# A change to a kernel

A Trainium2 kernel in raw Bass. Each change is traced through the code before it is run; then its result is given, and at the end why.

## The inputs

From the reference program:

~~~python
D_MODEL = 1024
BATCH = 1
SEQ = 512
DEPTH = 2
N_EVEN = (DEPTH + 1) // 2
N_ODD = DEPTH // 2
ALPHA = (2 * DEPTH) ** 0.25
BETA = (8 * DEPTH) ** -0.25
LN_EPS = 1e-5
SC_WIDTH = D_MODEL
SC_KERNEL = 3
SSM_INNER = D_MODEL
SSM_HEADDIM = 64
SSM_HEADS = SSM_INNER // SSM_HEADDIM
SSM_GROUPS = 2
SSM_STATE = 128
SSM_CONV = 4
SSM_CHUNK = 128
SSM_XBC = SSM_INNER + 2 * SSM_GROUPS * SSM_STATE
MIX0_IN = 3 * SC_WIDTH + SSM_INNER + SSM_XBC + SSM_HEADS
MIX0_OUT = SC_WIDTH + SSM_INNER
FOX_HEADS = 16
FOX_HEADDIM = D_MODEL // FOX_HEADS
FOX_WIDTH = FOX_HEADS * FOX_HEADDIM
FOX_IN = 3 * FOX_WIDTH + FOX_HEADS
FOX_BLOCK = 128
D_FF = 2816
FFN_KERNEL = 3
N_MIXERS = 2
N_ATTN_LAYERS = (DEPTH + N_MIXERS - 1) // N_MIXERS
N_GMLP_LAYERS = DEPTH // N_MIXERS
HEAD_DIM = 64
N_HEADS = D_MODEL // HEAD_DIM
N_KV_HEADS = N_HEADS // 4
KV_GROUP = N_HEADS // N_KV_HEADS
Q_WIDTH = N_HEADS * HEAD_DIM
KV_WIDTH = N_KV_HEADS * HEAD_DIM
QKV_WIDTH = Q_WIDTH + 2 * KV_WIDTH
GRID_W = 64
def setup_inputs(seed=0):
    out = dict(first_inputs(seed))
    for name, value in second_inputs(seed + 1).items():
        if name != "x":
            out[name + "_2"] = value
    return out
def setup_inputs(seed=0):
    import zlib
    import numpy as np
    out = dict(_drawn_inputs(seed))
    spreads = {}
    factors = {'ssm_conv_b': 8.0,
     'ssm_d': 3.624,
     'ssm_norm_g': 8.0,
     'ffn_conv_b': 8.0,
     'norm1_g_2': 3.237,
     'attn_q_norm_g_2': 8.0,
     'attn_k_norm_g_2': 8.0,
     'gmlp_b_in_2': 8.0,
     'gmlp_ln_g_2': 5.559,
     'gmlp_ln_b_2': 44.852,
     'gmlp_b_s_2': 5.918}
    for name, (base, spread) in spreads.items():
        noise = np.random.default_rng([zlib.crc32(name.encode()), seed]).standard_normal(out[name].shape)
        drawn = base * np.exp(spread * noise) if base else spread * noise
        out[name] = __import__('jax').numpy.asarray(drawn.astype(out[name].dtype))
    for name, factor in factors.items():
        out[name] = (out[name] * factor).astype(out[name].dtype)
    return out
~~~

## The kernel

This version passes the check below. Parts that the changes do not touch are left out, as marked.

~~~python
from contextlib import ExitStack
import numpy as np
import concourse.bass as bass
from concourse import mybir
F32 = mybir.dt.float32
F32R = mybir.dt.float32r
ALU = mybir.AluOpType
ACT = mybir.ActivationFunctionType
AX = mybir.AxisListType
P = 128
T = 512
NT = T // P
D = 1024
KD = D // P
HALF = 512
UNIT = 1024
RING = 4
# ... lines 18 to 20 left out
HD = 64
# ... lines 22 to 37 left out
LAG = 2
# ... lines 39 to 44 left out
U0 = {}
_n = 0
for _name, _k in UNITS:
    U0[_name] = _n
# ... lines 49 to 53 left out
PAIRS = dict(JIT)
# ... lines 55 to 59 left out
K_BUILDS, Q_FIRST, Q1_STEPS = 4, 2, 20
# ... lines 61 to 98 left out
def build(nc, a, out):
    with ExitStack() as ctx:
        build_in(ctx, nc, a, out)
def build_in(ctx, nc, a, out):
# ... lines 103 to 139 left out
    ident, tri, ones, cmask = (consts[:, i] for i in range(4))
# ... lines 141 to 159 left out
    ps = ctx.enter_context(nc.psum_tensor("ps", [P, 8, 512], F32))
# ... lines 161 to 207 left out
    qr = arena("qr", [P, NT, 16, HD], 40)
    kr = arena("kr", [P, NT, 4, 2, HD], 56)
# ... lines 210 to 213 left out
    gcs = arena("gcs", [P, 2, NT, 2, HD], 80)
    sqb = actmem("sqb", [P, NT, T], 0)
    qn = actmem("qn", [P, T], 8)
    ra = actmem("ra", [P, T], 10)
    rb = actmem("rb", [P, T], 12)
    hsum = actmem("hsum", [P, 3, NT, 8], 14)
# ... lines 220 to 235 left out
    raw_in = [sem(f"raw_in{i}") for i in range(RING)]
# ... lines 237 to 267 left out
    at_s, at_max, at_exp, at_rinv, at_tp, at_pt_a, at_pt_d, at_pv, at_r, at_o = (
# ... lines 269 to 271 left out
    q_sq, q_sum, q_std, q_step, v_ev, q1_copied, q1_sq, q1_step, bd_tp, bd_ev_a, bd_ev_d, qkg_in, q_tab = (
        sem(n) for n in ("q_sq", "q_sum", "q_std", "q_step", "v_ev", "q1_copied", "q1_sq", "q1_step", "build_tp",
# ... lines 274 to 304 left out
    for b, items in enumerate(blocks):
# ... lines 306 to 310 left out
        assert r <= P
    assert len(blocks) == NTAB
# ... lines 313 to 322 left out
    w_qkv, w_o = kview(a["attn_w_qkv_2"][0]), kview(a["attn_w_o_2"][0])
# ... lines 324 to 327 left out
    def run(eng, n, body):
        q, r = divmod(n, RING)
        if q > 1:
            with eng.Fori(0, q) as i:
                for j in range(RING):
                    body(i * RING + j, j)
        else:
            for j in range(q * RING):
# ... lines 336 to 347 stand in the diff
        v = sp.snap(x)
        sp.lower_val(v * 4)
        return v
# ... lines 351 to 354 left out
    def t_dst(s):
        return raw[:, s].rearrange("p (k n) -> p k n", k=2)
    def t_src(sp, w, pair, c0):
        return w[:, bass.ds(sp_value(sp, pair * 2), 2), c0:c0 + HALF]
    def sp_load(sp, start, e, j, src, dst):
        u = start + e
        s = (start + j) % RING
        if not isinstance(u, int):
            sp.wait_ge(w_lo, e + (start - RING + 1))
        elif u >= RING:
            sp.wait_ge(w_lo, u - RING + 1)
        sp.dma_start(dst, src).then_inc(raw_in[s], 16)
    def sp_params(sp):
# ... lines 368 to 370 left out
        for i, name in enumerate(("ssm_dt_bias", "ssm_a_log", "ssm_d", "fox_b_f")):
            sp.dma_start(small[:, i], a[name].to_broadcast([P, 16])).then_inc(small_in, 16)
        sp.dma_start(wf_raw[:], w_in0[:, :, DT_COL:DT_COL + 16]).then_inc(small_in, 16)
    def load_x(eng, t, h, arrived):
        c = slice(h * HALF, (h + 1) * HALF)
        eng.dma_start(xres[:, t:t + 2, c], a["x"][0].rearrange("(t p) d -> p t d", p=P)[:, t:t + 2, c]).then_inc(arrived, 16)
    def sp_f(sp, name, w, c0, n=None, off=0):
        start, n = U0[name] + off, n or NUNITS[name]
        if start == 0:
            sp.dma_start(consts[:, 0], a["consts"][:, 0]).then_inc(ident_in, 16)
            load_x(sp, 0, 0, xa_in)
            for e in range(RING):
                sp_load(sp, 0, e, e, f_src(sp, w, c0, e), f_dst(e))
# ... lines 384 to 388 left out
        run(sp, n, lambda e, j: sp_load(sp, start, e, j, f_src(sp, w, c0, e), f_dst((start + j) % RING)))
    def sp_pairs(sp, name, w, c_even, c_odd, n):
        start = U0[name]
        def body(i):
            for j in range(RING):
                c0 = (c_even, c_odd)[j % 2] + (j // 2) * P
                s = (start + j) % RING
                at_col = sp_value(sp, i * (2 * P) + c0)
                sp.wait_ge(w_lo, i * RING + (start + j - RING + 1))
# ... lines 398 to 406 stand in the diff
        for h in range(2):
            g0 = 24 * h + 16
            sp.dma_start(gate_rows[2 * L + h].rearrange("(k p) -> p k", p=P), modc[:, L, g0:g0 + KD],
# ... lines 410 to 412 left out
    def _(sp):
        sp_f(sp, "xbc", w_in0, XBC_COL)
        sp_t(sp, "z", w_in0, 4, [ZCOL, ZCOL + HALF])
        sp_pairs(sp, "scp", w_in0, SC_C, SC_H, 16)
        sp_f(sp, "scb", w_in0, SC_B)
        sp_t(sp, "out0", w_out0, 8, [0, HALF])
        sp_pairs(sp, "up0", w_up[0], D_FF, 0, 44)
        sp_t(sp, "dn0", w_dn[0], 11, [0, HALF])
        sp_gate_rows(sp, 0)
        sp_f(sp, "fqk", w_fox, 0)
        sp_t(sp, "fv", w_fox, 4, [2 * D, 2 * D + HALF])
        sp_t(sp, "fo", w_fo, 4, [0, HALF])
# ... lines 425 to 431 stand in the diff
        start = U0["gv"]
        with sp.Fori(0, 6) as h:
            for j in range(4):
                s = (start + j) % RING
                at_col = sp_value(sp, h * HALF + GM_HALF)
                sp.wait_ge(w_lo, h * 4 + (start + j - RING + 1))
                sp.dma_start(t_dst(s), w_gin[:, 2 * j:2 * j + 2, bass.ds(at_col, HALF)]).then_inc(raw_in[s], 16)
        sp_f(sp, "gu", w_gin, 0)
        sp_t(sp, "go", w_gout, 12, [0, HALF])
        sp_f(sp, "mu1", w_mi[1], 0)
        sp_t(sp, "md1", w_mo[1], 16, [0, HALF])
        y_out = out[0].rearrange("(t p) d -> p t d", p=P)
        sp.wait_ge(res_add, 60)
        sp.dma_start(y_out[:, :, 0:HALF], xres[:, :, 0:HALF]).then_inc(out_in, 16)
        for t in range(NT):
            sp.wait_ge(res_add, 60 + t + 1)
            sp.dma_start(y_out[:, t, HALF:], xres[:, t, HALF:]).then_inc(out_in, 16)
        sp.wait_ge(out_in, 16 * (NT + 1))
    @block.gpsimd
    def _(pool):
# ... lines 452 to 454 left out
        def rope_q1():
            n = 0
            def step(ins):
                nonlocal n
                ins.then_inc(q1_step, 1)
                n += 1
            heads8 = lambda x: x.rearrange("p (h d) -> p h d", d=HD)
            pair = lambda x: x.rearrange("p (h d e) -> p h d e", d=HD // 2, e=2)
            for t in range(NT):
                pool.wait_ge(q1_copied, t + 1)
                pool.tensor_tensor(sqb[:, t], q1raw[:, t], q1raw[:, t], ALU.mult).then_inc(q1_sq, 1)
            pool.wait_ge(q_sum, 15)
            for t in range(NT):
                tabs = gcs[:, 0, t, 1].rearrange("p (d e) -> p d e", e=2)
# ... lines 469 to 494 left out
    def act_whi(act, start, e, j):
        u, s = start + e, (start + j) % RING
        if isinstance(u, int) and u >= LAST:
            return
        wait_raw(act, start, e, j)
        if not isinstance(u, int):
            act.wait_ge(unit_done, e + (start - RING + 1))
        elif u >= RING:
            act.wait_ge(unit_done, u - RING + 1)
        act.activation(whi[:, s], raw[:, s], ACT.Copy).then_inc(w_hi, 1)
    AHEAD = 3
# ... lines 506 to 527 left out
    def act_xbc(act):
        S = U0["xbc"]
# ... lines 530 to 560 left out
        S, n = U0[name], NUNITS[name]
        run(act, n, lambda e, j: act_whi(act, S + AHEAD, e, j))
    def act_z(act):
        S = U0["z"]
        def silu(h):
            act.wait_ge(unit_done, S + 4 * h + 4)
            for t in range(NT):
                act.activation(zs[:, t, h * HALF:(h + 1) * HALF], ps[:, 4 * (1 - h) + t], ACT.Silu).then_inc(z_done, 1)
# ... lines 569 to 581 left out
    def act_mix(act):
        S = U0["scp"]
# ... lines 584 to 592 left out
    def act_ssd_at(act, v):
        if v in TOK_AT:
            for g in range(4 * v, 4 * v + 4, 2):
                t, r = divmod(g, 3)
                act.wait_ge(tok_tp, g + 1)
                if r < 2:
                    act.activation(xs_tok[:, t, r * HALF:(r + 1) * HALF], ps[:, g % 4], ACT.Copy).then_inc(tok_ev_a, 1)
# ... lines 600 to 626 left out
    def act_out0_head(act, split, step):
# ... lines 628 to 631 left out
        act.activation(mv[:], sumsq[:], ACT.Sqrt, scale=1.0 / HALF, bias=eps_ln[:, 0:1]).then_inc(gt_std, 1)
# ... lines 633 to 638 left out
    def act_first_splits(act, src):
        for m in range(2):
            act.activation(ahi[:, m], src[:, 2 * m:2 * m + 2], ACT.Copy).then_inc(a_hi, 1)
    def act_jit(act, name, src, after_h0=None, last=False, head=None):
        H, S, A = PAIRS[name], U0[name], A0[name]
        def split(m0, e, j, k0):
            k = k0 + e
            x = src[:, 2 * k:2 * k + 2] if isinstance(k, int) else src[:, bass.ds(e * 2 + 2 * k0, 2)]
            act.activation(ahi[:, (m0 + j) % 2], x, ACT.Copy).then_inc(a_hi, 1)
        def step(m0, k0, e, j, whi_too=True):
            if whi_too:
                act_whi(act, S + m0 + 1, e, j)
            act.wait_ge(unit_done, e + (S + m0 - 1))
            split(m0, e, j, k0)
# ... lines 653 to 659 left out
        run(act, H - first, lambda e, j: step(first, first, e, j))
        for e in range(3):
            step(H + e, e, 0, 0)
        if after_h0:
            after_h0()
        n = H - 3 - (1 if last else 0)
        if n:
            run(act, n, lambda e, j: step(H + 3, 3, e, j))
        if last:
            step(2 * H - 1, H - 1, 0, 0, whi_too=False)
    def act_next_whi(act, name, k):
        act_whi(act, END[name] + k, 0, 0)
    def act_sqrt_table(act, n):
        act.activation(warm[:, n:n + 1], eps_ln[:, 0:1], ACT.Sqrt)
    def load_gb(act, dst, g_ap, b_ap):
        act.dma_start(dst[:, 0], g_ap.to_broadcast([P, D])).then_inc(gb_in, 16)
        act.dma_start(dst[:, 1], b_ap.to_broadcast([P, D])).then_inc(gb_in, 16)
# ... lines 677 to 687 left out
    def act_ffn(act, L):
        S, FA, FD = U0[f"up{L}"], 66 * L, 110 * L
        for lo, hi, ada in FFN_PARTS:
            if lo == 10:
                act_first_splits(act, hid_ff)
            with act.Fori(lo, hi) as i:
                for b in range(2):
                    pr = i * 2 + b
                    act_whi(act, S + AHEAD, i * RING + 2 * b, 2 * b)
# ... lines 697 to 714 left out
    def act_fox_qk(act):
        S = U0["fqk"]
# ... lines 717 to 729 left out
    def act_attn(act, A, ptb, causal, hook=None, build=None):
        B, G = 64 * A, 32 * A
        def p_out(w):
# ... lines 733 to 739 left out
            act.activation(ptb[:, z, 0:N], ps[:, TBANK, 0:N], ACT.Copy).then_inc(at_pt_a, 1)
# ... lines 741 to 763 left out
    def act_rms_tail(act, s, r, name, early):
# ... lines 765 to 767 left out
        for t in range(NT):
# ... lines 769 to 772 left out
            act.activation(junk[:, HALF:], xres[:, t, HALF:], ACT.Square, accum_out=sumsq[:, t, 1:2]).then_inc(sq_done, 1)
            act.wait_ge(sq_done, 8 * s + t + 1)
            act_rms_std(act, s, t, 1.0 / D, mv[:, t, 1:2])
    def act_double_tail(act, r, name):
        def square(t):
# ... lines 778 to 782 left out
            act_rms_std(act, 0, t, 1.0 / D, eps_ln[:, 1:2])
        def norm(t, h):
            c = slice(h * HALF, (h + 1) * HALF)
# ... lines 786 to 802 left out
            norm(t, 1)
    def act_qkv(act):
        S = U0["qkv"]
# ... lines 806 to 831 stand in the diff
    def act_q1_std(act):
        act.wait_ge(q_sum, 14)
        act.activation(hsum[:, 1], hsum[:, 0], ACT.Sqrt, scale=1.0 / HD, bias=eps_ln[:, 1:2]).then_inc(q_std, 1)
    def act_build_at(act, g):
        p = g // 4 + 1
        if g % 4 == 0 and Q_FIRST <= p < 8:
            act.wait_ge(bd_tp, K_BUILDS + p + 1)
            act.activation(qT[:, p], ps[:, RBANK], ACT.Copy, scale=HD ** -0.5).then_inc(bd_ev_a, 1)
    def act_gate(act, s):
        act.wait_ge(gate_out, 64)
        act.dma_start(gate[:], gate_rows[s:s + 1].to_broadcast([P, D])).then_inc(gate_in, 16)
    def act_mlp(act, L):
        S = U0[f"mu{L}"]
        def unit(e, j):
            act_whi(act, S + AHEAD, e, j)
# ... lines 847 to 859 left out
    def act_gv(act):
        S = U0["gv"]
        def load_bias(hh):
            if hh >= 2:
                act.wait_ge(gv_add, 4 * (hh - 1))
            c0 = GM_HALF + hh * HALF
            act.dma_start(bb[:, hh % 2], a["gmlp_b_in_2"][:, c0:c0 + HALF].to_broadcast([P, HALF])
                          ).then_inc(bb_in[hh % 2], 16)
# ... lines 868 to 871 left out
        for e in range(25):
# ... lines 873 to 882 left out
            if e and e % 4 == 0:
                hh = e // 4 - 1
                for t in range(NT):
                    act.wait_ge(gv_add, 4 * hh + t + 1)
# ... lines 887 to 892 left out
    def act_gu(act):
        S = U0["gu"]
# ... lines 895 to 911 left out
    def gate_head(s):
        def head(act, split, step):
# ... lines 914 to 923 left out
            act.wait_ge(unit_done, U0[("o", "md0", "go", "md1")[s]])
# ... lines 925 to 927 left out
    def _(act):
        act_params(act)
        for u in range(AHEAD + 1):
            act_whi(act, u, 0, 0)
# ... lines 932 to 942 left out
        act.dma_start(wf_raw[:], w_fox[:, :, 3 * D:3 * D + 16]).then_inc(small_in, 16)
# ... lines 944 to 949 left out
        act.activation(ident_r[:], ident, ACT.Copy).then_inc(mask_ready, 1)
# ... lines 951 to 957 left out
        act_jit(act, "dn1", hid_ff, head=ffn_head(1))
        act_double_tail(act, 3, "dn1")
        norm_scale = lambda s: (lambda k: nscale[:, s, k:k + 1])
        norm_shift = lambda s: (lambda k: modc[:, s // 2, 24 * (s % 2) + k:24 * (s % 2) + k + 1])
        act_xt(act, 4, norm_scale(0), norm_shift(0))
# ... lines 963 to 968 stand in the diff
                act.wait_ge(at_o, 12)
                act_first_splits(act, oT2)
        act_attn(act, 1, ptb2, False, hook=beside, build=lambda g: act_build_at(act, g))
        for s, (name, src) in enumerate((("o", oT2), ("md0", hid_mlp), ("go", vg), ("md1", hid_mlp))):
# ... lines 973 to 982 left out
            if name == "md1":
                act_jit(act, name, src, last=True, head=gate_head(s))
            else:
                act_jit(act, name, src, after_h0=lambda: squares(0), head=gate_head(s))
# ... lines 987 to 1006 left out
    def dve_xbc(dve):
        with dve.Fori(0, 3) as i:
            for j in range(4):
                c, src = cv0[:, j % 2], ps[:, bank_f(j)]
                dve.wait_ge(xbc_aff, i * 4 + (j + 1))
                for k in range(3):
# ... lines 1013 to 1015 left out
                    dve.scalar_tensor_tensor(c[:, d:], src[:, :T - d], col("ssmw", i * 4 + (12 * (2 - k) + j)), c[:, d:],
                                             ALU.mult, ALU.add).then_inc(xbc_conv, 1)
    def dve_soft(dve, s_dve, s_act, base_mm, bias, positive, dst):
        n = [0]
        def step(ins):
            ins.then_inc(s_dve, 1)
            n[0] += 1
            dve.wait_ge(s_dve, n[0])
# ... lines 1024 to 1056 left out
    def dve_mix(dve):
        S = U0["scp"]
# ... lines 1059 to 1072 left out
    def dve_ssd_at(dve, v):
        if v in TOK_AT:
            for g in range(4 * v + 1, 4 * v + 4, 2):
                t, r = divmod(g, 3)
                dve.wait_ge(tok_tp, g + 1)
                if r < 2:
                    dve.tensor_copy(xs_tok[:, t, r * HALF:(r + 1) * HALF], ps[:, g % 4]).then_inc(tok_ev_d, 1)
# ... lines 1080 to 1101 left out
        if v in CB_AT:
            c = CB_AT.index(v)
            dve.wait_ge(ssd_cb, c + 1)
            dve.tensor_tensor(cbm[:], ps[:, 0, 0:256].rearrange("p (g t) -> p g t", g=2),
                              tri.unsqueeze(1).to_broadcast([P, 2, P]), ALU.mult).then_inc(ssd_cbm, 1)
# ... lines 1107 to 1111 left out
            for g in range(2):
                m = mbuf[:, 8 * g:8 * g + 8]
                dve.wait_ge(ssd_e, 2 * c + g + 1)
                dve.tensor_tensor(m, m, cbm[:, g].unsqueeze(1).to_broadcast([P, 8, P]), ALU.mult).then_inc(ssd_m, 1)
        if v in OFF_IN_AT[1:]:
            c = OFF_IN_AT.index(v)
            dve.wait_ge(ssd_y, 4 * c)
            dve.tensor_tensor(xs_tok[:, c], xs_tok[:, c], y_off[:], ALU.add).then_inc(ssd_y, 1)
# ... lines 1120 to 1122 left out
        if v in Y_AT:
# ... lines 1124 to 1126 left out
            if c < NT - 1:
# ... lines 1128 to 1130 left out
                else:
                    dve.wait_ge(ssd_prev, 2 * c)
                    dve.tensor_tensor(prev[:], st, prev[:], ALU.add).then_inc(ssd_prev, 1)
            dve.wait_ge(ssd_y, 4 * c + 1)
            dve.tensor_tensor(y, ps[:, 0:2].rearrange("p b n -> p (b n)"), y, ALU.add).then_inc(ssd_y, 1)
# ... lines 1136 to 1147 left out
    def dve_first_splits(dve, name, src):
        for m in range(2):
            dve.wait_ge(a_hi, A0[name] + m + 1)
            dve.tensor_tensor(alo[:, m], src[:, 2 * m:2 * m + 2], ahi[:, m].bitcast(F32), ALU.subtract).then_inc(a_lo, 1)
    def dve_jit(dve, name, src, after_h0, head=None, head_at=2, done=0):
        H, A = PAIRS[name], A0[name]
        def step(m0, k0, e, j):
            dve.wait_ge(a_hi, e + (A + m0 + 1))
            x = src[:, 2 * (k0 + e):2 * (k0 + e) + 2] if isinstance(e, int) else src[:, bass.ds(e * 2 + 2 * k0, 2)]
            s = (m0 + j) % 2
            dve.tensor_tensor(alo[:, s], x, ahi[:, s].bitcast(F32), ALU.subtract).then_inc(a_lo, 1)
# ... lines 1159 to 1169 left out
    def wait_tile(eng, r, name, t):
        if t < NT - 1:
            eng.wait_ge(tile_done, 3 * r + t + 1)
        else:
            eng.wait_ge(unit_done, END[name])
    def dve_ln_tile(dve, r, h, t):
        x = xres[:, t, h * HALF:(h + 1) * HALF]
        n = 8 * r + 4 * h + t + 1
        dve.scalar_tensor_tensor(x, x, ALPHA, ps[:, 4 * h + t], ALU.mult, ALU.add).then_inc(res_add, 1)
        dve.wait_ge(res_add, n)
        dve.bn_stats(stats[:, t, h], x).then_inc(stat_done, 1)
    def dve_ln_half0(dve, r, name):
        dve.wait_ge(unit_done, U0[name] + PAIRS[name])
# ... lines 1183 to 1232 left out
    def dve_resid(dve, r, k):
        def scale(t):
            dve.tensor_tensor(xres[:, t], nrm[:, t], gb[:, 0], ALU.mult).then_inc(res_mul, 1)
        def shift(t):
            dve.wait_ge(res_mul, 4 * r + t + 1)
            dve.tensor_tensor(xres[:, t], xres[:, t], gb[:, 1], ALU.add).then_inc(res_done, 1)
# ... lines 1239 to 1253 left out
    def dve_ffn(dve, L):
        FA, FD = 66 * L, 110 * L
        accf = acc[:].rearrange("p m n -> p (m n)")
        for lo, hi, ada in FFN_PARTS:
            if lo == 10:
                dve_first_splits(dve, f"dn{L}", hid_ff)
            with dve.Fori(lo, hi) as i:
                for b in range(2):
                    pr = i * 2 + b
                    for z, (x, half, w) in enumerate(((gt, 2 * b, "g"), (ut, 2 * b + 1, "u"))):
                        dve.wait_ge(ff_act, i * 6 + (FA + 3 * b + 1 + z))
                        for k in range(2):
# ... lines 1266 to 1268 left out
                            dve.scalar_tensor_tensor(x[:, b, d:], ps[:, bank_f(half), :T - d], col(f"cw{L}_{1 - k}{w}", pr),
                                                     x[:, b, d:], ALU.mult, ALU.add).then_inc(ff_dve, 1)
# ... lines 1271 to 1285 left out
    def dve_mod(dve, L):
        for b in range(12):
            dve.wait_ge(mod_tp, 12 * L + b + 1)
            dve.tensor_reduce(modc[:, L, 4 * b:4 * b + 4], ps[:, 4 + b % 4].rearrange("p (m n) -> p m n", n=P), AX.X,
                              ALU.add).then_inc(mod_sum, 1)
# ... lines 1291 to 1313 left out
    def dve_fv(dve):
        S = U0["fv"]
        for h in range(2):
            dve.wait_ge(unit_done, S + 4 * h + 4)
            for t in range(NT):
                dve.tensor_copy(vtok[:, t, h * HALF:(h + 1) * HALF], ps[:, 4 * h + t]).then_inc(fv_ev, 1)
    def dve_attn(dve, A, oT, ptb, causal, hook=None):
        B, G = 64 * A, 32 * A
        def pv_out(pr):
            dve.wait_ge(at_r, 8 * A + pr + 1)
            dve.tensor_copy(rinv_t[:], ps[:, RBANK]).then_inc(at_rc, 1)
            dve.wait_ge(at_pv, G + 4 * pr + 4)
            dve.wait_ge(at_rc, 8 * A + pr + 1)
            dve.tensor_tensor(oT[:, pr], ps[:, OBANK], rinv_t[:], ALU.mult).then_inc(at_o, 1)
        for g in range(32 + LAG):
            if hook:
                hook(g)
            if g < 32:
                N = (QT[g % 4] + 1) * P if causal else T
                dve.wait_ge(at_s, G + g + 1)
# ... lines 1334 to 1336 left out
            if w >= 0:
# ... lines 1338 to 1342 left out
                dve.tensor_copy(ptb[:, z + 1, 0:N], ps[:, TBANK + 1, 0:N]).then_inc(at_pt_d, 1)
            if g % 4 == 1 and g > 4:
# ... lines 1345 to 1347 left out
                if pr:
                    dve.wait_ge(at_r, 8 * A + pr)
                dve.wait_ge(at_rv, 8 * A + pr + 1)
                dve.tensor_copy(rdup[:].rearrange("p i (b d) -> p (i b) d", d=HD),
                                rowst[:, 2, 8 * pr:8 * pr + 8].unsqueeze(2).to_broadcast([P, 8, HD])).then_inc(at_rinv, 1)
# ... lines 1353 to 1355 left out
    def dve_gated_tile(dve, s, h, t):
# ... lines 1357 to 1359 left out
        dve.tensor_tensor(xres[:, t, c], part, xres[:, t, c], ALU.add).then_inc(res_add, 1)
    def dve_gated_half0(dve, s, name):
        dve.wait_ge(unit_done, U0[name] + PAIRS[name])
# ... lines 1363 to 1365 left out
    def dve_rms_tail(dve, s, name):
# ... lines 1367 to 1370 left out
        def norm(t, h):
            c = slice(h * HALF, (h + 1) * HALF)
            dve.tensor_scalar(nrm[:, t, c], xres[:, t, c], rstd[:, t:t + 1], None, ALU.mult).then_inc(nrm_done, 1)
        dve.wait_ge(sq_done, 8 * (s + 1))
        dve.tensor_scalar(mv[:, :, 1], sumsq[:, :, 0], 1.0 / D, EPS, ALU.mult, ALU.add).then_inc(half_sq, 1)
# ... lines 1376 to 1391 left out
    def dve_qkv(dve):
# ... lines 1393 to 1395 left out
        for z in range(2):
            g2 = qkg[:, z].rearrange("p (d e) -> p d e", e=2)
            dve.tensor_tensor(gcs[:, z, :, 0], cs[:, :, 0], qkg[:, z].unsqueeze(1).to_broadcast([P, NT, HD]), ALU.mult
                              ).then_inc(q_tab, 1)
            for e in range(2):
                sin = lambda x: x.rearrange("p t (d e) -> p t d e", e=2)[:, :, :, e]
# ... lines 1402 to 1409 stand in the diff
                dve.tensor_reduce(hsum[:, 0, t, 0:nh], sqb[:, t, 0:w].rearrange("p (h d) -> p h d", d=HD), AX.X, ALU.add
                                  ).then_inc(q_sum, 1)
# ... lines 1412 to 1444 stand in the diff
            dve.wait_ge(q1_sq, t + 1)
            dve.tensor_reduce(hsum[:, 0, t], sqb[:, t].rearrange("p (h d) -> p h d", d=HD), AX.X, ALU.add
                              ).then_inc(q_sum, 1)
    def dve_q1_rstd(dve):
        dve.wait_ge(q_std, 3)
        dve.reciprocal(hsum[:, 2], hsum[:, 1]).then_inc(q_sum, 1)
    def dve_mlp(dve, L):
# ... lines 1452 to 1455 left out
        run(dve, 28, unit)
# ... lines 1457 to 1459 left out
    def dve_gm(dve):
        S = U0["gv"]
        part = lambda x: x.rearrange("p (c n) -> p c n", n=P)
        for hh in range(6):
            dve.wait_ge(unit_done, S + 4 * hh + 4)
            dve.wait_ge(bb_in[hh % 2], 16 * (hh // 2 + 1))
            for t in range(NT):
                dve.tensor_tensor(vg_part(t, 4 * hh, 4 * hh + 4), part(ps[:, 4 * ((hh + 1) % 2) + t]), part(bb[:, hh % 2]),
                                  ALU.add).then_inc(gv_add, 1)
            for t in range(NT):
                dve.wait_ge(gv_gelu, 4 * hh + t + 1)
                dve.bn_stats(stats[:, t, hh], vg_part(t, 4 * hh, 4 * hh + 4)).then_inc(gv_stat, 1)
# ... lines 1472 to 1483 left out
        for cc in range(NGM):
            b = cc % 2
            for r0, r1, g in gm_pieces(cc):
                dve.scalar_tensor_tensor(gk[r0:r1, b], rs_b[r0:r1, g], col("glnb", cc)[r0:r1], bs_b[r0:r1, g],
                                         ALU.mult, ALU.add).then_inc(gm_k, 1)
# ... lines 1489 to 1491 left out
            dve.scalar_tensor_tensor(gz[:, b].rearrange("p (n q) -> p n q", q=P),
                                     ps[:, cc % 4].rearrange("p (n q) -> p n q", q=P), col("glng", cc),
                                     gk[:, b].unsqueeze(1).to_broadcast([P, NT, P]), ALU.mult, ALU.add).then_inc(gm_z, 1)
# ... lines 1495 to 1562 left out
        for s, (name, src) in enumerate((("o", oT2), ("md0", hid_mlp), ("go", vg), ("md1", hid_mlp))):
# ... lines 1564 to 1621 left out
        S, n = U0[name], NUNITS[name]
# ... lines 1623 to 1699 left out
    def pe_t_x(pe, name, halves, free):
        S = U0[name]
# ... lines 1702 to 1730 left out
    def pe_t_jit(pe, name, free, mid=None, head=None, q=None):
        H, S, A = PAIRS[name], U0[name], A0[name]
        for h in range(2):
            for s, v in free(h):
                pe.wait_ge(s, v)
            def unit(m0, e, j, first):
                pe.wait_ge(a_lo, e + (A + m0 + 1))
# ... lines 1738 to 1762 left out
    def pe_z(pe):
        S = U0["z"]
# ... lines 1765 to 1773 left out
    def pe_mix(pe):
        S = U0["scp"]
# ... lines 1776 to 1787 left out
    def pe_ssd_at(pe, v):
# ... lines 1789 to 1832 left out
        if v in Y_AT:
            c = Y_AT.index(v)
            pe.wait_ge(ssd_x, 2 * c + 2)
            for h in range(HEADS):
                if h % 8 == 0:
                    pe.wait_ge(ssd_m, 2 * c + h // 8 + 1)
                ins = pe.matmul(ps[:, h // 8, (h % 8) * HD:(h % 8 + 1) * HD], mbuf[:, h], xdt[:, h * HD:(h + 1) * HD],
                                start=True, stop=True)
            if c < NT - 1:
                if c:
                    pe.wait_ge(ssd_y, 4 * c)
                for g in range(2):
                    ins = pe.matmul(ps[:, 2 + g], b_tok[:, c, g * P:(g + 1) * P], xdd[:, g * HALF:(g + 1) * HALF],
                                    start=True, stop=True)
            ins.then_inc(ssd_mm, 1)
    def pe_gate_tp(pe, k0):
# ... lines 1849 to 1851 left out
        for k in range(k0, k0 + 4):
            if k >= 4:
                pe.wait_ge(gt_ev, k - 3)
            for t in range(NT):
                ins = pe.transpose(ps[:, 4 + k % 4, t * P:(t + 1) * P], xs_tok[:, t, k * P:(k + 1) * P], ident)
# ... lines 1857 to 1864 left out
    def pe_cum(pe):
        pe.wait_ge(fl_dve, 12)
        for t in range(NT):
            for i in range(t + 1):
# ... lines 1869 to 1875 stand in the diff
            pe.wait_ge(at_pt_a, G + g + 1)
            pe.wait_ge(at_pt_d, G + g + 1)
            if i == 0 and pr:
                pe.wait_ge(at_o, 8 * A + pr)
            if causal:
                i = QT[i]
            last = i if causal else NT - 1
            for c in range(last + 1):
                for b in range(2):
                    ins = pe.matmul(ps[64 * b:64 * b + 64, OBANK, i * P:(i + 1) * P], v_of(2 * pr + b, c),
                                    ptb[:, (2 * g + b) % TSLOTS, c * P:(c + 1) * P], start=c == 0, stop=c == last)
            ins.then_inc(at_pv, 1)
        def spread(pr):
            pe.wait_ge(at_rinv, 8 * A + pr + 1)
            if build:
                pe.wait_ge(bd_ev_a, K_BUILDS + min(pr + 1, 8 - Q_FIRST))
            for i in range(NT):
                q = QT[i] if causal else i
# ... lines 1894 to 1904 stand in the diff
                    if w:
                        pe.wait_ge(at_pt_d if b else at_pt_a, G + w)
                    for c in range(QT[w % 4] + 1 if causal else NT):
                        ins = pe.transpose(ps[:, TBANK + b, c * P:(c + 1) * P],
                                           pbuf[:, (2 * w + b) % PSLOTS, c * P:(c + 1) * P], ident)
                    ins.then_inc(at_tp, 1)
            if w >= 1:
                weigh(w - 1)
                if w % 4 == 0:
                    spread(w // 4 - 1)
            if build:
                build(g)
    def scores_fox(pe, g):
# ... lines 1918 to 1920 left out
            h, bank = 2 * (g // 4) + b, 2 * (g % 2) + b
            pe.matmul(ps[:, bank, 0:N], qh[:, h, i * P:N], kh[:, h, 0:N], start=True, stop=False)
            ins = pe.matmul(ps[:, bank, i * P:N], ident_r[:], cmask_r[:], start=False, stop=True)
# ... lines 1924 to 1934 stand in the diff
            for b in range(2):
                r, n = slice(64 * b, 64 * b + 64), slice(256 * c, 256 * c + 256)
                ins = pe.matmul(ps[:, 2 * (g % 2) + b, n], qT[r, p, i * P:(i + 1) * P], kT[r, p // 2, n],
                                start=True, stop=True)
        return ins
    def pe_qkv(pe):
        S = U0["qkv"]
        def units(h, js):
            for j in js:
                pe_t_unit(pe, S + 4 * h, j, j, 4 * ((h + 1) % 2), xhi[:, 2 * j:2 * j + 2], xlo[:, 2 * j:2 * j + 2], j == 0,
                          blocks=None if h else 32 + 2 * j)
        pe.wait_ge(res_add, 32)
        for j in range(4):
            units(0, [j])
            if j == 0:
                for k in range(4, KD):
# ... lines 1951 to 1970 stand in the diff
        ins.then_inc(bd_tp, 1)
    def pe_build_at(pe, g):
        p = g // 4 + 1
# ... lines 1974 to 1979 stand in the diff
    def pe_mod(pe, L):
        pe.wait_ge(ada_acc, 32 * (L + 1))
        pe.wait_ge(ff_dve, 110 * (L + 1))
        for b in range(12):
            if b >= 4:
                pe.wait_ge(mod_sum, 12 * L + b - 3)
            for i in range(4):
                ins = pe.transpose(ps[:, 4 + b % 4, i * P:(i + 1) * P], acc[:, 4 * b + i], ident)
            ins.then_inc(mod_tp, 1)
    def pe_gm(pe):
        S, SU = U0["gv"], U0["gu"]
# ... lines 1991 to 2003 left out
        for j in range(4):
# ... lines 2005 to 2008 left out
            if j == 1:
                pe.wait_ge(xt_ev, 48)
                pe.wait_ge(ws_in, 16)
                for g in range(GM_GROUPS):
                    ins = pe.transpose(ps[:, g // 4, (g % 4) * P:(g % 4 + 1) * P], wsraw[:, g], ident)
# ... lines 2014 to 2041 left out
    def _(pe):
# ... lines 2043 to 2059 left out
        pe_attn(pe, 0, ptb1, True, scores_fox, lambda h, c: vtok[:, c, h * HD:(h + 1) * HD])
        pe_t_jit(pe, "fo", q=3, free=lambda h: ((at_exp, 64),) if h == 0 else ((at_pt_a, 32), (at_pt_d, 32), (at_o, 8)))
        pe_f(pe, "up1", lambda i, j: (ff_dve, i * 10 + (110 + 5 * (j // 2) - 10 + 2 + 2 * (j % 2))), q=3,
             first=((res_add, 24),))
        pe_t_jit(pe, "dn1", q=4, free=lambda h: ((xt_ev, 24),) if h == 0 else ((mod_done, 2),),
# ... lines 2065 to 2071 stand in the diff
        pe_gm(pe)
        pe_t_jit(pe, "go", q=7, free=lambda h: ((gm_z, NGM),) if h == 0 else ((gu_ev, NGM),))
        pe_f(pe, "mu1", lambda i, j: (mlp_done, i * 4 + (j + 29)), q=7, first=((res_add, 56),))
        pe_t_jit(pe, "md1", free=lambda h: ((xt_ev, 56),) if h == 0 else ((mlp_done, 64),))
def kernel(**inputs):
# ... lines 2077 to 2085 left out
    out = nc.dram_tensor("out", (1, T, D), F32, kind="ExternalOutput").ap()
    build(nc, aps, out)
    r = run_bass_kernel_spmd(nc, [arrays], core_ids=[0])
    return r.results[0]["out"]
~~~

## The check

Each version is built for the chip and then run in the instruction-level simulator with its race detector on. The run must end, and the outputs must be finite and agree with the reference within bounds. A version can fail by a data race, a semaphore race, a deadlock, NaN or inf, wrong values, a read of memory that it has not written, or a refusal by the build. The simulator fills memory that was never written with NaN and refuses most reads of bytes that still belong to an earlier tile. The race detector takes semaphore waits and drains, with what follows from them, as order. Queue order serves between TensorE's matmuls and transposes, except in the row-tile case below; on another engine it does not order a compute instruction's write after an earlier compute instruction's read, whatever the distance. It also counts as data races, when nothing orders them, two engines on one PSUM bank and 32-partition quadrant, reads included; two matmuls from different row tiles of one tiling mode into one bank and quadrant; and two Pool instructions in which different Q7 cores both read or both write the same 16 partitions, the cores being counted from each operand's start partition. A wait on an engine's compute instruction covers its earlier compute instructions. Most reads of SBUF or PSUM bytes last written under another tensor's name are refused, padding included.

## Change 1, to the kernel above

~~~diff
--- before.py
+++ after.py
@@ -336,12 +336,14 @@
                 body(j, j)
         for j in range(r):
             body(q * RING + j, j)
+    def loads_until(u):
+        return u // RING + 1 + min(max((u - U0["qkv"]) // RING + 1, 0), 2)
     def wait_raw(eng, start, e, j):
         s = (start + j) % RING
         if isinstance(e, int):
-            eng.wait_ge(raw_in[s], 16 * ((start + e) // RING + 1))
+            eng.wait_ge(raw_in[s], 16 * loads_until(start + e))
         else:
-            eng.wait_ge(raw_in[s], (e - j) * 4 + 16 * ((start + j) // RING + 1))
+            eng.wait_ge(raw_in[s], (e - j) * 4 + 16 * loads_until(start + j))
     def sp_value(sp, x):
         if isinstance(x, int):
             return x
@@ -398,9 +400,16 @@
                 sp.dma_start(f_dst(s), w[:, :, bass.ds(at_col, P)]).then_inc(raw_in[s], 16)
         with sp.Fori(0, n // RING) as i:
             body(i)
-    def sp_t(sp, name, w, pairs, cols):
+    def sp_qkv_mixed(sp, h):
+        w = w_qkv.rearrange("p c (b m) -> p c b m", m=HALF)
+        for e in range(4):
+            u = U0["qkv"] + 4 * h + e
+            for k in range(2):
+                sp_load(sp, u, 0, 0, w[:, 2 * e + k, 0::2, 256 * h:256 * h + 256],
+                        t_dst(u % RING)[:, k].rearrange("p (b m) -> p b m", b=2))
+    def sp_t(sp, name, w, pairs, cols, off=0):
         for h, c0 in enumerate(cols):
-            start = U0[name] + h * pairs
+            start = U0[name] + h * pairs + off
             run(sp, pairs, lambda e, j: sp_load(sp, start, e, j, t_src(sp, w, e, c0), t_dst((start + j) % RING)))
     def sp_gate_rows(sp, L):
         sp.wait_ge(mod_done, L + 1)
@@ -425,7 +434,9 @@
         sp_pairs(sp, "up1", w_up[1], D_FF, 0, 44)
         sp_t(sp, "dn1", w_dn[1], 11, [0, HALF])
         sp_gate_rows(sp, 1)
-        sp_t(sp, "qkv", w_qkv, 4, [D, 0, HALF])
+        for h in range(2):
+            sp_qkv_mixed(sp, h)
+        sp_t(sp, "qkv", w_qkv, 4, [HALF], off=8)
         sp_t(sp, "o", w_o, 4, [0, HALF])
         sp_f(sp, "mu0", w_mi[0], 0)
         sp_t(sp, "md0", w_mo[0], 16, [0, HALF])
@@ -806,26 +817,26 @@
         act.dma_start(cs[:], a["cs"].rearrange("(t p) a d -> p t a d", p=P)).then_inc(qkg_in, 16)
         act.dma_start(qkg[:, 0], a["attn_q_norm_g_2"].to_broadcast([P, HD])).then_inc(qkg_in, 16)
         act.dma_start(qkg[:, 1], a["attn_k_norm_g_2"].to_broadcast([P, HD])).then_inc(qkg_in, 16)
-        for e in range(13):
-            if e < 12:
-                act_whi(act, S + AHEAD, e, e % 4)
+        for e in range(12):
+            act_whi(act, S + AHEAD, e, e % 4)
             if e in (4, 8):
                 hh = e // 4 - 1
-                b0, nh = (4, 4) if hh == 0 else (0, 8)
+                b0, nh = (4, 8) if hh == 0 else (0, 4)
                 act.wait_ge(unit_done, S + e)
                 if hh:
                     act.wait_ge(q_sum, 5)
                 for t in range(NT):
                     act.activation(sqb[:, t, 0:nh * HD], ps[:, b0 + t, 0:nh * HD], ACT.Square).then_inc(q_sq, 1)
-                if hh == 0:
+                if hh:
                     for t in range(NT):
                         act.activation(v2[:, t], ps[:, b0 + t, 256:512], ACT.Copy).then_inc(v_ev, 1)
                 act.wait_ge(q_sum, 5 * hh + 4)
                 act.activation(hsum[:, 1, :, 0:nh], hsum[:, 0, :, 0:nh], ACT.Sqrt, scale=1.0 / HD,
                                bias=eps_ln[:, 1:2]).then_inc(q_std, 1)
         for j in range(K_BUILDS):
-            act.wait_ge(bd_tp, j + 1)
+            act.wait_ge(bd_tp, j + 1 if j < 2 else j + 3)
             act.activation(kT[:, j], ps[:, j], ACT.Copy).then_inc(bd_ev_a, 1)
+    def act_q1_raw(act):
         act.wait_ge(unit_done, END["qkv"])
         for t in range(NT):
             act.activation(q1raw[:, t], ps[:, 4 + t], ACT.Copy).then_inc(q1_copied, 1)
@@ -963,6 +974,8 @@
         act_next_whi(act, "dn1", 2)
         act_qkv(act)
         def beside(g):
+            if g == 1:
+                act_q1_raw(act)
             if g == 4:
                 act_q1_std(act)
             if g == 28:
@@ -1402,8 +1415,13 @@
                 dve.tensor_tensor(sin(gcs[:, z, :, 1]), sin(cs[:, :, 1]),
                                   g2[:, :, 1 - e].unsqueeze(1).to_broadcast([P, NT, HD // 2]), ALU.mult).then_inc(q_tab, 1)
         dve.wait_ge(q_tab, 6)
+        def step(ins):
+            nonlocal n
+            ins.then_inc(q_step, 1)
+            n += 1
         for hh in range(2):
-            b0, nh = (4, 4) if hh == 0 else (0, 8)
+            b0, nz = (4, 2) if hh == 0 else (0, 1)
+            nh = 4 * nz
             w = nh * HD
             for t in range(NT):
                 dve.wait_ge(q_sq, 4 * hh + t + 1)
@@ -1412,33 +1430,28 @@
             dve.wait_ge(q_std, hh + 1)
             dve.reciprocal(hsum[:, 2, :, 0:nh], hsum[:, 1, :, 0:nh]).then_inc(q_sum, 1)
             dve.wait_ge(q_sum, 5 * hh + 5)
-            z = 1 - hh
             for t in range(NT):
-                src = ps[:, b0 + t, 0:w].rearrange("p (h d) -> p h d", d=HD)
-                v3 = lambda x: x[:, 0:w].rearrange("p (h d) -> p h d", d=HD)
-                pair = lambda x: x[:, 0:w].rearrange("p (h d e) -> p h d e", d=HD // 2, e=2)
-                tabs = gcs[:, z, t, 1].rearrange("p (d e) -> p d e", e=2)
-                def step(ins):
-                    nonlocal n
-                    ins.then_inc(q_step, 1)
-                    n += 1
+                v3 = lambda x: x.rearrange("p (h d) -> p h d", d=HD)
+                v4 = lambda x: x[:, 0:w].rearrange("p (z h d) -> p z h d", z=nz, d=HD)
+                pair = lambda x, e: x[:, 0:w].rearrange("p (z h d e) -> p z h d e", z=nz, e=2, d=HD // 2)[:, :, :, :, e]
+                tabs = gcs[:, 0:nz, t, 1].rearrange("p z (d e) -> p z d e", e=2)
                 if n:
                     dve.wait_ge(q_step, n)
-                step(dve.tensor_tensor(v3(qn), src, hsum[:, 2, t, 0:nh].unsqueeze(2).to_broadcast([P, nh, HD]), ALU.mult))
+                step(dve.tensor_tensor(v3(qn[:, 0:w]), v3(ps[:, b0 + t, 0:w]),
+                                       hsum[:, 2, t, 0:nh].unsqueeze(2).to_broadcast([P, nh, HD]), ALU.mult))
                 dve.wait_ge(q_step, n)
-                step(dve.tensor_tensor(v3(ra), v3(qn), gcs[:, z, t, 0].unsqueeze(1).to_broadcast([P, nh, HD]), ALU.mult))
+                step(dve.tensor_tensor(v4(ra), v4(qn), gcs[:, 0:nz, t, 0].unsqueeze(2).to_broadcast([P, nz, 4, HD]), ALU.mult))
                 for e in range(2):
-                    step(dve.tensor_tensor(pair(rb)[:, :, :, e], pair(qn)[:, :, :, 1 - e],
-                                           tabs[:, :, e].unsqueeze(1).to_broadcast([P, nh, HD // 2]), ALU.mult))
+                    step(dve.tensor_tensor(pair(rb, e), pair(qn, 1 - e),
+                                           tabs[:, :, :, e].unsqueeze(2).to_broadcast([P, nz, 4, HD // 2]), ALU.mult))
                 dve.wait_ge(q_step, n)
-                if hh:
-                    step(dve.tensor_tensor(qr[:, t, 0:8], v3(ra), v3(rb), ALU.add))
-                else:
-                    twice = lambda x: v3(x).unsqueeze(2).to_broadcast([P, 4, 2, HD])
+                step(dve.tensor_tensor(qr[:, t, 4 * hh:4 * hh + 4], v3(ra[:, 0:256]), v3(rb[:, 0:256]), ALU.add))
+                if hh == 0:
+                    twice = lambda x: v3(x[:, 256:512]).unsqueeze(2).to_broadcast([P, 4, 2, HD])
                     step(dve.tensor_tensor(kr[:, t], twice(ra), twice(rb), ALU.add))
-        assert n == 40
+        assert n == 44
         for p in range(Q_FIRST):
-            dve.wait_ge(bd_tp, K_BUILDS + p + 1)
+            dve.wait_ge(bd_tp, 2 + p + 1)
             dve.tensor_scalar(qT[:, p], ps[:, 2 + p], HD ** -0.5, None, ALU.mult).then_inc(bd_ev_d, 1)
     def dve_q1_sums(dve):
         for t in range(NT):
@@ -1869,7 +1882,7 @@
                 ins = pe.matmul(ps[0:16, 1, t * P:(t + 1) * P], sm[:, 9, i], tri if i == t else ones,
                                 start=i == 0, stop=i == t)
         ins.then_inc(cum_mm, 1)
-    def pe_attn(pe, A, ptb, causal, scores, v_of, build=None):
+    def pe_attn(pe, A, ptb, causal, scores, v_of, build=None, begun=0):
         B, G = 64 * A, 32 * A
         def weigh(g):
             pr, i = g // 4, g % 4
@@ -1894,11 +1907,13 @@
                 ins = pe.transpose(ps[:, RBANK, q * P:(q + 1) * P], rdup[:, i], ident)
             ins.then_inc(at_r, 1)
         for g in range(32 + LAG + 1):
-            if g < 32:
+            if begun <= g < 32:
                 if g >= 2:
                     pe.wait_ge(at_exp, B + 2 * g - 2)
                 scores(pe, g).then_inc(at_s, 1)
             w = g - LAG
+            if w == 0 and A:
+                pe.wait_ge(q1_copied, 4)
             if 0 <= w < 32:
                 pe.wait_ge(at_exp, B + 2 * w + 2)
                 for b in range(2):
@@ -1924,11 +1939,12 @@
         return ins
     def scores_gqa(pe, g):
         p, i = divmod(g, 4)
+        if g == 0:
+            pe.wait_ge(bd_ev_d, 1)
+            pe.wait_ge(bd_ev_a, 2)
         if g == 1:
-            pe.wait_ge(bd_ev_d, Q_FIRST)
-        if g == LAG:
-            pe.wait_ge(q1_copied, 4)
-        if i == 0:
+            pe.wait_ge(bd_ev_a, K_BUILDS)
+        if i == 0 and p:
             pe.wait_ge(bd_ev_d, min(p + 1, Q_FIRST))
             pe.wait_ge(bd_ev_a, max(K_BUILDS, K_BUILDS + p + 1 - Q_FIRST))
         for c in range(2):
@@ -1951,20 +1967,24 @@
                     pe_xt_late(pe, 4, k)
         pe.wait_ge(xt_ev, 32)
         units(1, range(4))
-        pe.wait_ge(q_step, 5 * 3 + 1)
+        pe.wait_ge(q_step, 6 * 3 + 1)
+        units(2, [0, 1])
+        pe.wait_ge(q_step, 24 + 5 * 3 + 1)
         pe.wait_ge(v_ev, 4)
-        units(2, range(3))
-        pe.wait_ge(q_step, 20 + 5 * 3 + 1)
-        for h in range(4):
-            for t in range(NT):
-                ins = pe.transpose(ps[:, h, t * P:(t + 1) * P], kr[:, t, h].rearrange("p b d -> p (b d)"), ident)
-            ins.then_inc(bd_tp, 1)
+        for j in range(2):
+            pe_build_k(pe, j)
+        for p in range(Q_FIRST):
+            pe_build_q(pe, p, 2 + p)
+        units(2, [2])
+        scores_gqa(pe, 0).then_inc(at_s, 1)
+        pe.wait_ge(bd_ev_d, Q_FIRST)
+        for j in range(2, 4):
+            pe_build_k(pe, j)
         units(2, [3])
-        pe.wait_ge(q_step, 40)
-        for p in range(Q_FIRST):
-            if p == 0:
-                pe.wait_ge(bd_ev_a, K_BUILDS)
-            pe_build_q(pe, p, 2 + p)
+    def pe_build_k(pe, j):
+        for t in range(NT):
+            ins = pe.transpose(ps[:, j, t * P:(t + 1) * P], kr[:, t, j].rearrange("p b d -> p (b d)"), ident)
+        ins.then_inc(bd_tp, 1)
     def pe_build_q(pe, p, bank):
         for t in range(NT):
             ins = pe.transpose(ps[:, bank, t * P:(t + 1) * P], qr[:, t, 2 * p:2 * p + 2].rearrange("p b d -> p (b d)"), ident)
@@ -1974,6 +1994,8 @@
         if g % 4 == 0 and Q_FIRST <= p < 8:
             if p > Q_FIRST:
                 pe.wait_ge(at_rc, 8 + p - Q_FIRST)
+            if p == Q_FIRST:
+                pe.wait_ge(q_step, 44)
             if p >= 4:
                 pe.wait_ge(q1_step, Q1_STEPS)
             pe_build_q(pe, p, RBANK)
@@ -2065,7 +2087,7 @@
                  head=lambda pe: pe_mod(pe, 1))
         pe_qkv(pe)
         pe_attn(pe, 1, ptb2, False, scores_gqa, lambda h, c: v2[:, c, (h // 4) * HD:(h // 4 + 1) * HD],
-                build=lambda g: pe_build_at(pe, g))
+                build=lambda g: pe_build_at(pe, g), begun=1)
         pe_t_jit(pe, "o", q=5, free=lambda h: ((at_exp, 128),) if h == 0 else ((at_o, 16), (at_pt_a, 64), (at_pt_d, 64)))
         pe_f(pe, "mu0", lambda i, j: (mlp_done, i * 4 + (j - 3)), q=5, first=((res_add, 40),))
         pe_t_jit(pe, "md0", q=6, free=lambda h: ((xt_ev, 40),) if h == 0 else ((mlp_done, 32),))
~~~

### Trace

1. The hunks in order.
   - `loads_until` and `wait_raw`: thresholds on `raw_in[s]`, in both the integer and the loop form.
   - `sp_qkv_mixed`, `sp_t(off=8)`: qkv units 0 to 7 are loaded by two DMAs each, units 8 to 11 by one.
   - `act_qkv`: square sizes swapped, V copy moved to hh=1, `bd_tp` waits 1, 2, 5, 6. The q1 copy moves to `act_q1_raw` at hook g=1.
   - `dve_qkv`: merged Q/K rope over `qn`, `ra`, `rb`, `qr`, `kr`; `q_step` now totals 44; Q evacuations wait for `bd_tp` 3 and 4.
   - `pe_attn(begun=1)` and the `q1_copied` wait moved to w=0.
   - `scores_gqa` waits, `pe_qkv` reordered, `pe_build_k` added, `pe_build_at` waits for `q_step` 44.

2. Source and destination of the mixed load. The weight has 1024 + 512 = 1536 columns, hence 3 blocks of 512, and `0::2` takes blocks 0 and 2. For h=0 the columns are 0-255 (Q) and 1024-1279 (K). For h=1 they are 256-511 (Q) and 1280-1535 (V). The destination `[:, k]` is 512 elements seen as 2 by 256. Shapes agree, and units 8 to 11 at `HALF` bring Q 512-1023. No column is missed.

3. Integer form of `loads_until`. For unit U0+0 in slot s, plain loads give u//4+1 and the extra is (0)//4+1 = 1. One unit with two DMAs adds 32 to that slot, so the total is right. For U0+4 the extra is 2; for U0+8 it is min(3, 2) = 2. A later loop with start+j beyond U0+8 has extra 2 constantly, and each trip adds 16. Those forms hold whatever U0 is modulo 4.

4. Does any runtime loop begin before U0["qkv"] and reach into it? In the loop form the extra is evaluated only at start+j, and `(e - j) * 4` adds 16 per trip. The loops that convert ahead are the candidates. In `act_jit`, `step` calls `act_whi(act, S + m0 + 1, e, j)`, and the last run is `n = H - 3 - (1 if last else 0)`, `run(act, n, lambda e, j: step(H + 3, 3, e, j))`. For "dn1", each half has 11 units (`sp_t(sp, "dn1", w_dn[1], 11, ...)`, 2816/256 = 11), so H = 11, and `last` is False. Then n = 8, q = 2, and q > 1 takes `eng.Fori(0, q)`. The start given to `act_whi` is S + 15.

5. Units of that loop: trip 0 covers S+15 to S+18, trip 1 covers S+19 to S+22. "dn1" owns S to S+21, so S+22 is the next group's first unit, U0["qkv"] by the SP load order. The `last` form drops exactly this step's conversion (`whi_too=False`), which confirms that the step goes one unit past the end. `act_next_whi(act, "dn1", 2)` and `S + AHEAD` at the start of `act_qkv` fit it too: units 0 to 2 are converted before `act_qkv`.

6. The threshold there: j = 3, start+j = S+18, which is U0-4. The extra is max((-4)//4+1, 0) = 0. With e-j = 4 the wait is 16 + 16*((S+18)//4+1) = 16N, where N = (S+22)//4+1. Before this unit the slot holds 16(N-1). `sp_qkv_mixed` then issues two DMAs, k=0 and k=1, each `.then_inc(raw_in[s], 16)`, reaching 16(N+1). The wait asks for only one of the two.

7. Does another wait before `act.activation(whi[:, s], raw[:, s], ACT.Copy)` cover the second DMA? The following `act.wait_ge(unit_done, e + (start-RING+1))` counts PE units up to S+18 and concerns the old contents of `whi`. The preceding instructions wait for older units. Nothing there follows from the k=1 DMA. The activation reads all 1024 elements of slot s, both k halves, while the second half may be in flight.

8. Are the two DMAs ordered, so that 16N at least means k=0? `sp_load` waits on the same `w_lo` value for both, and no wait for the first stands between them. The DMA page of the Trainium skill says that two DMAs through one queue are not ordered, and that with two in flight on one semaphore an intermediate count can be filled by either's engine completions. So the wait at 16N can be met by k=0, by k=1 or by a mix.

9. Remaining places. `q_step`: hh=0 makes 6 per tile (24), hh=1 makes 5 per tile (20), total 44, agreeing with the assertion. PE waits for 19, tile 3's `qn`, before units(2) overwrite banks 4 to 7. It waits for 24+16 = 40 and `v_ev` 4 before banks 0 to 3 are overwritten.

10. `bd_tp` order is k0, k1, q0, q1, k2, k3. ACT's 1, 2, 5, 6 and DVE's 3, 4 match it. k2 and k3 go to banks 2 and 3 after `bd_ev_d` 2. Scores g=0 use banks 0 and 1 after `bd_ev_a` 2, and g=1 uses 2 and 3 after `bd_ev_a` 4. These close.

11. `q1_copied` at w=0 comes with g=2. ACT supplies it at hook g=1, and needs only `unit_done` END, which PE issues within `pe_qkv`. No cycle shows. `kr` reads `ra[:, 256:512]`, written in `dve_qkv` only at hh=0 with w=512, which is when it is read. The strided halves stay in SBUF on VectorE.

12. Forecast. The count in step 6 is wrong on every schedule: a wait at 16N on `raw_in[s]` that two unordered DMA increments can meet. The unordered read of `raw[:, s]` in step 7 follows from it and comes later. The wait is reached first, so a semaphore race is the likelier first report, with a data race close behind.

Verdict before the run: it fails with a semaphore race (chance of passing: 5 in 100).

### Result

The version failed with a semaphore race.

~~~text
SemaphoreRace: Activation (I-3773) waits for semaphore $100 raw_in0 >= 912, which can be met by SP (I-972) (incremented it to 912) and also by SP (I-974) (incremented it to 928): on hardware the wait may pass after either.
~~~

## Trying a fix

Steps 4 to 8 found this: Activation (I-3773) is the `act_jit` "dn1" loop's last conversion, unit `U0["qkv"]`. Its threshold 912 is 16*57, hence unit 224 in slot 0, while SP (I-972) and (I-974) raise `raw_in0` to 912 and 928. Peeling that final step lets the integer `loads_until(224)` ask for 928.

~~~diff
--- before.py
+++ after.py
@@ -676,5 +676,6 @@
         n = H - 3 - (1 if last else 0)
         if n:
-            run(act, n, lambda e, j: step(H + 3, 3, e, j))
+            run(act, n - 1, lambda e, j: step(H + 3, 3, e, j))
+            step(H + 3, 3, n - 1, (n - 1) % RING)
         if last:
             step(2 * H - 1, H - 1, 0, 0, whi_too=False)
~~~

For "dn1" n is 8, so seven steps run unrolled and the eighth has integer e = 7: the wait becomes 16*(57+1) = 928, both DMAs. Slots, `ahi` parity and all other counts stay the same, since (n-1) % RING equals the old j. For n = 1 the run is empty. The main risk is a fault in the reordered builds and early scores that this report hid; the traced counts there close. Chance of passing: 77 in 100.

The patched version passed the check.

The pass confirms the peeled step and, in the simulator, the reordered builds and early scores; the patched version was not run on a chip. It cures the fault and adds no wait. It gives up the two-trip loop for "dn1", and likely for "dn0", which has the same load count and needs no peel. The forecast's n = 8 rests on H = 11, inferred from the load call, as the pair table is left out. No other printed loop that needs mending shows.

## Why change 1 failed

A wait on one semaphore that both DMAs of a split load raise has to count both increments if it is to cover the whole load. The message names the race: either increment can meet the wait. The increment that the wait does not count would be safe if it were ordered after the wait or after the increments that the wait counts, and here it is ordered after neither. The DMA page of the Trainium skill supports it: only the full count means that the data has landed. Before the change every unit raised its slot once, so the linear loop form was right across the group boundary too. On a chip the `act.activation(whi[:, s], raw[:, s], ACT.Copy)` could read a half that has not landed, so harm is possible (not run).

The trace in hindsight. The forecast before the first run was right. Steps 5 and 6 decided it: the dn1 loop ends on S+22, and its threshold is taken at S+18 with extra 0.

The integer totals of step 3 recount as 928, 960 and 976 for units 224, 228 and 232. The `q_step` values 19, 40 and 44 in step 9 also hold.

Step 4 inferred H = 11 for dn1 from the SP call, as the pair table is left out; the message agrees with it. The doubt about a second fault in steps 9 to 11 is settled for the simulator: those lines stand in the patched version, which passed.

To carry over. When a load is split into two DMAs on a ring semaphore, evaluate every wait for that unit and for the later units of its slot, above all one in a runtime loop that converts ahead from the previous group, where a linear threshold cannot take up the extra increment midway.
